# Routing of the last two token tiles in one batch, filler matmuls that keep TensorE clocked up, and an early index for the first gathers

A Trainium2 kernel in Tile, reviewed for correctness before it was run.

## The reference

~~~python
import math
import jax, jax.numpy as jnp
from jax import lax
import numpy as np
D_MODEL = 1024
BATCH = 1
SEQ = 1024
DEPTH = 1
HEAD_DIM = 64
N_HEADS_DIL = 8
N_HEADS_FOX = 8
D_DIL = N_HEADS_DIL * HEAD_DIM
D_FOX = N_HEADS_FOX * HEAD_DIM
D_MIX = D_DIL + D_FOX
D_IN = 3 * D_DIL + 3 * D_FOX + N_HEADS_FOX
DILATED_BRANCHES = ((128, 1), (512, 4), (2048, 16))
SEG = 128
BLOCK_Q = 128
N_BUCKETS = 32
MAX_DISTANCE = 2048
N_GROUPS = 4
EXPERTS_PER_GROUP = 8
N_EXPERTS = N_GROUPS * EXPERTS_PER_GROUP
TOP_K_IN_GROUP = 2
D_EXPERT = 256
EPS = 1e-6
SCALE = HEAD_DIM ** -0.5
NEG_INF = -1e30
kernel_name = "hymba_dilated_fox_hmoe_layer"
def _rmsnorm(x, g):
    x32 = x.astype(jnp.float32)
    y = x32 * lax.rsqrt(jnp.mean(x32 * x32, axis=-1, keepdims=True) + EPS)
    return (y * g.astype(jnp.float32)).astype(x.dtype)
def _t5_bucket(dist):
    max_exact = N_BUCKETS // 2
    d32 = jnp.maximum(dist, 1).astype(jnp.float32)
    large = max_exact + (jnp.log(d32 / max_exact) / math.log(MAX_DISTANCE / max_exact)
                         * (N_BUCKETS - max_exact)).astype(jnp.int32)
    large = jnp.minimum(large, N_BUCKETS - 1)
    return jnp.where(dist < max_exact, dist, large)
def _dilated_branch(q, k, v, rel_bias, dilation):
    B, T, H, Dh = q.shape
    L = T // dilation
    nb = -(-L // SEG)
    L_pad = nb * SEG
    def to_sub(a):
        a = a.reshape(B, L, dilation, H, Dh).transpose(0, 2, 1, 3, 4)
        a = jnp.pad(a, ((0, 0), (0, 0), (0, L_pad - L), (0, 0), (0, 0)))
        return a.reshape(B, dilation, nb, SEG, H, Dh)
    qs, ks, vs = to_sub(q), to_sub(k), to_sub(v)
    def with_prev(a):
        prev = jnp.pad(a, ((0, 0), (0, 0), (1, 0), (0, 0), (0, 0), (0, 0)))[:, :, :-1]
        return jnp.concatenate([prev, a], axis=3)
    kk, vv = with_prev(ks), with_prev(vs)
    i = jnp.arange(SEG)[:, None]
    j = jnp.arange(2 * SEG)[None, :]
    m = i - j + SEG
    band = (m >= 0) & (m <= SEG)
    bias = rel_bias[_t5_bucket(jnp.clip(m, 0, SEG) * dilation)]
    bias = bias.transpose(2, 0, 1).astype(jnp.float32)
    blk = jnp.arange(nb)[:, None, None]
    valid = band[None] & (blk * SEG - SEG + j[None] >= 0)
    s = jnp.einsum('brnqhd,brnkhd->brnhqk', qs, kk,
                   preferred_element_type=jnp.float32) * SCALE + bias
    s = jnp.where(valid[:, None], s, NEG_INF)
    mx = jnp.max(s, axis=-1, keepdims=True)
    p = jnp.exp(s - mx)
    den = jnp.sum(p, axis=-1, keepdims=True)
    o = jnp.einsum('brnhqk,brnkhd->brnqhd', (p / den).astype(v.dtype), vv)
    lse = (mx + jnp.log(den))[..., 0].transpose(0, 1, 2, 4, 3)
    def from_sub(a):
        a = a.reshape(B, dilation, L_pad, *a.shape[4:])[:, :, :L]
        a = jnp.moveaxis(a, 1, 2)
        return a.reshape(B, T, *a.shape[3:])
    return from_sub(o), from_sub(lse)
def _dilated_attention(q, k, v, rel_bias):
    outs, lses = [], []
    for _, dilation in DILATED_BRANCHES:
        o, l = _dilated_branch(q, k, v, rel_bias, dilation)
        outs.append(o)
        lses.append(l)
    w = jax.nn.softmax(jnp.stack(lses), axis=0)
    return jnp.einsum('gbth,gbthd->bthd', w.astype(q.dtype), jnp.stack(outs))
def _forgetting_attention(q, k, v, log_f):
    B, T, H, Dh = q.shape
    nq = T // BLOCK_Q
    c = jnp.cumsum(log_f, axis=1)
    c_k = c.transpose(0, 2, 1)
    k_pos = jnp.arange(T)
    qb = q.reshape(B, nq, BLOCK_Q, H, Dh).transpose(1, 0, 2, 3, 4)
    cb = c.reshape(B, nq, BLOCK_Q, H).transpose(1, 0, 3, 2)
    starts = jnp.arange(nq) * BLOCK_Q
    def block(args):
        qi, ci, t0 = args
        s = jnp.einsum('bqhd,bkhd->bhqk', qi, k, preferred_element_type=jnp.float32) * SCALE
        s = s + ci[..., None] - c_k[:, :, None, :]
        q_pos = t0 + jnp.arange(BLOCK_Q)
        s = jnp.where(k_pos[None, :] <= q_pos[:, None], s, NEG_INF)
        p = jax.nn.softmax(s, axis=-1)
        return jnp.einsum('bhqk,bkhd->bqhd', p.astype(v.dtype), v)
    o = lax.map(block, (qb, cb, starts))
    return o.transpose(1, 0, 2, 3, 4).reshape(B, T, H, Dh)
def _hierarchical_moe(xt, w_rg, b_rg, w_re, b_re, w_gate, w_up, w_down):
    N = xt.shape[0]
    group_logits = (xt @ w_rg + b_rg).astype(jnp.float32)
    group_probs = jax.nn.softmax(group_logits, axis=-1)
    g1, g_idx = lax.top_k(group_probs, 1)
    expert_logits = (xt @ w_re + b_re).astype(jnp.float32).reshape(N, N_GROUPS, EXPERTS_PER_GROUP)
    sel = jnp.take_along_axis(expert_logits, g_idx[:, :, None], axis=1)[:, 0]
    top_v, top_i = lax.top_k(sel, TOP_K_IN_GROUP)
    g2 = jax.nn.softmax(top_v, axis=-1)
    expert_id = g_idx * EXPERTS_PER_GROUP + top_i
    combine = jnp.sum(jax.nn.one_hot(expert_id, N_EXPERTS, dtype=jnp.float32)
                      * (g1 * g2)[..., None], axis=1).astype(xt.dtype)
    y = jnp.zeros_like(xt)
    for e in range(N_EXPERTS):
        he = jax.nn.silu(xt @ w_gate[e]) * (xt @ w_up[e])
        y = y + combine[:, e:e + 1] * (he @ w_down[e])
    return y
def setup_inputs(seed: int = 0) -> dict:
    key = jax.random.key(seed)
    ks = jax.random.split(key, 20)
    f32 = jnp.float32
    nrm = lambda k, shape, s: jax.random.normal(k, shape, f32) * s
    return {
        "x": nrm(ks[0], (BATCH, SEQ, D_MODEL), 1.0),
        "w_in": nrm(ks[1], (DEPTH, D_MODEL, D_IN), D_MODEL ** -0.5),
        "b_forget": 2.0 + nrm(ks[2], (DEPTH, N_HEADS_FOX), 0.5),
        "attn_norm": 1.0 + nrm(ks[3], (DEPTH, D_MODEL), 0.02),
        "out_norm_dil": 1.0 + nrm(ks[4], (DEPTH, D_DIL), 0.02),
        "out_norm_fox": 1.0 + nrm(ks[5], (DEPTH, D_FOX), 0.02),
        "w_out": nrm(ks[6], (DEPTH, D_MIX, D_MODEL), D_MIX ** -0.5),
        "ffn_norm": 1.0 + nrm(ks[7], (DEPTH, D_MODEL), 0.02),
        "w_router_group": nrm(ks[8], (DEPTH, D_MODEL, N_GROUPS), D_MODEL ** -0.5),
        "b_router_group": nrm(ks[9], (DEPTH, N_GROUPS), 0.01),
        "w_router_expert": nrm(ks[10], (DEPTH, D_MODEL, N_EXPERTS), D_MODEL ** -0.5),
        "b_router_expert": nrm(ks[11], (DEPTH, N_EXPERTS), 0.01),
        "w_expert_gate": nrm(ks[12], (DEPTH, N_EXPERTS, D_MODEL, D_EXPERT), D_MODEL ** -0.5),
        "w_expert_up": nrm(ks[13], (DEPTH, N_EXPERTS, D_MODEL, D_EXPERT), D_MODEL ** -0.5),
        "w_expert_down": nrm(ks[14], (DEPTH, N_EXPERTS, D_EXPERT, D_MODEL), D_EXPERT ** -0.5),
        "rel_bias": nrm(ks[15], (N_BUCKETS, N_HEADS_DIL), 0.5),
        "final_norm": 1.0 + nrm(ks[16], (D_MODEL,), 0.02),
    }
def reference(x, w_in, b_forget, attn_norm, out_norm_dil, out_norm_fox, w_out, ffn_norm,
              w_router_group, b_router_group, w_router_expert, b_router_expert,
              w_expert_gate, w_expert_up, w_expert_down, rel_bias, final_norm):
    B, T, D = x.shape
    splits = [D_DIL, 2 * D_DIL, 3 * D_DIL, 3 * D_DIL + D_FOX, 3 * D_DIL + 2 * D_FOX,
              3 * D_DIL + 3 * D_FOX]
    for layer in range(DEPTH):
        h = _rmsnorm(x, attn_norm[layer])
        proj = h @ w_in[layer]
        qa, ka, va, qf, kf, vf, f_pre = jnp.split(proj, splits, axis=-1)
        heads = lambda a, n: a.reshape(B, T, n, HEAD_DIM)
        o_dil = _dilated_attention(heads(qa, N_HEADS_DIL), heads(ka, N_HEADS_DIL),
                                   heads(va, N_HEADS_DIL), rel_bias)
        log_f = jax.nn.log_sigmoid((f_pre + b_forget[layer]).astype(jnp.float32))
        o_fox = _forgetting_attention(heads(qf, N_HEADS_FOX), heads(kf, N_HEADS_FOX),
                                      heads(vf, N_HEADS_FOX), log_f)
        o_dil = _rmsnorm(o_dil.reshape(B, T, D_DIL), out_norm_dil[layer])
        o_fox = _rmsnorm(o_fox.reshape(B, T, D_FOX), out_norm_fox[layer])
        x = x + jnp.concatenate([o_dil, o_fox], axis=-1) @ w_out[layer]
        h2 = _rmsnorm(x, ffn_norm[layer]).reshape(B * T, D)
        y = _hierarchical_moe(h2, w_router_group[layer], b_router_group[layer],
                              w_router_expert[layer], b_router_expert[layer],
                              w_expert_gate[layer], w_expert_up[layer], w_expert_down[layer])
        x = x + y.reshape(B, T, D)
    return _rmsnorm(x, final_norm)
_drawn_inputs = setup_inputs
def setup_inputs(seed=0):
    import zlib
    import numpy as np
    out = dict(_drawn_inputs(seed))
    spreads = {}
    factors = {'out_norm_dil': 3.134,
     'out_norm_fox': 3.173,
     'ffn_norm': 2.757,
     'b_router_group': 6.914,
     'b_router_expert': 4.002,
     'final_norm': 2.867}
    for name, (base, spread) in spreads.items():
        noise = np.random.default_rng([zlib.crc32(name.encode()), seed]).standard_normal(out[name].shape)
        drawn = base * np.exp(spread * noise) if base else spread * noise
        out[name] = __import__('jax').numpy.asarray(drawn.astype(out[name].dtype))
    for name, factor in factors.items():
        out[name] = (out[name] * factor).astype(out[name].dtype)
    return out
~~~

## The kernel before

This version passed the check below.

Parts that the change does not touch are left out, as marked.

~~~python
import math
from contextlib import ExitStack
import numpy as np
import concourse.bass as bass
import concourse.tile as tile
from concourse import mybir
from concourse._compat import with_exitstack
from concourse.masks import make_identity
F32 = mybir.dt.float32
F32R = mybir.dt.float32r
BF = mybir.dt.bfloat16
I32 = mybir.dt.int32
AF = mybir.ActivationFunctionType
ALU = mybir.AluOpType
AX = mybir.AxisListType
PSUM = bass.MemoryType.PSUM
DRAM = bass.MemoryType.DRAM
P = 128
T = 1024
D = 1024
NT = T // P
KT = D // P
NE = 32
FE = 256
EPS = 1e-6
NEG = -1e30
BIG = 3e38
RW = 1152
RC = 288
NR = 8
FIX1 = 1
GA = 0
KS = 1
GQ = lambda nc: nc.gpsimd
NW = 0
DV = 0
HS, HQ = 1, 1
EC, PL = 1, ()
LH = 0
S1 = 1
AHD = ("r2 r3", "r4 r5", "s0 r6 r7", "r8 d6", "d0 d1", "d2 d3", "r9", "d4 d5")
LATE = ("r10",)
FIX2 = 1
XF = (0, 0, 1, 1, 0, 0, 1, 2)
FSE, FSO = 25, 25
BT = 8
ORD = ((0, 1, 2, 3), (1, 2, 3, 0))
F7 = 41
NK = 3
SP = 1
# ... lines 51 to 53 left out
AHEAD = 4
ND = 7
EV = 0
OOB = 4 * T
@with_exitstack
def hymba_layer(ctx, tc, x, w_in, b_forget, attn_norm, out_norm_dil, out_norm_fox, w_out, ffn_norm,
# ... lines 60 to 64 left out
    dram = ctx.enter_context(tc.tile_pool(name="dram", bufs=1, space=DRAM))
    const = ctx.enter_context(tc.tile_pool(name="const", bufs=1))
    bigp = ctx.enter_context(tc.tile_pool(name="bigp", bufs=4))
    ps = ctx.enter_context(tc.tile_pool(name="ps", bufs=1, space=PSUM))
    def bank(tag, bufs):
        return ps.tile([P, 512], F32, tag=tag, name=tag, bufs=bufs)
    b_s = lambda: bank("s", 3)
    b_pt = lambda: bank("pt", 2)
    b_pv = lambda: bank("pv", 1)
    b_pj = lambda: bank("pj", 2)
    R_d = dram.tile([8, RW], F32, name="R_d")
    G_d = dram.tile([8, P, RW], F32, name="G_d")
    C_d = dram.tile([8, T], F32, name="C_d")
    O_d = dram.tile([T, D], F32, name="O_d")
    XD_d = dram.tile([T, D], F32, name="XD_d")
    X2_d = dram.tile([T, D + 4], F32, name="X2_d")
    Y_d = dram.tile([2 * T, D], F32, name="Y_d")
    def bc_rows(src, n):
        return bass.AP(tensor=src.tensor, offset=src.offset, ap=[[0, P], [1, n]])
    def split(hi, lo, src, eng=None):
        ins = nc.scalar.activation(hi, src, AF.Copy)
        (eng or nc.vector).tensor_tensor(lo, src, hi, op=ALU.subtract)
        return ins
    warm = const.tile([P, 1], F32, name="warm")
    nc.vector.memset(warm, 1.0)
    nc.scalar.activation(warm, warm, AF.Sqrt)
    ident = const.tile([P, P], F32, name="ident")
    make_identity(nc, ident)
    identb = const.tile([P, P], BF, name="identb")
    nc.vector.tensor_copy(identb, ident)
    maskb = const.tile([P, P], BF, name="maskb")
    tri = const.tile([P, P], F32, name="tri")
    ones = const.tile([P, P], F32, name="ones")
    onesb = const.tile([P, P], BF, name="onesb")
    stri = const.tile([P, P], BF, name="stri")
    jp = const.tile([P, P], F32, name="jp")
    nc.gpsimd.iota(jp, pattern=[[1, P]], base=0, channel_multiplier=-1, allow_small_or_imprecise_dtypes=True)
    nc.vector.tensor_scalar(maskb, jp, 0.0, NEG, op0=ALU.is_gt, op1=ALU.mult)
    nc.vector.tensor_scalar(tri, jp, 0.0, None, op0=ALU.is_ge)
    nc.vector.tensor_scalar(stri, jp, 0.0, None, op0=ALU.is_gt)
    nc.vector.memset(ones, 1.0)
    nc.vector.memset(onesb, 1.0)
    zeros = const.tile([P, P], F32, name="zeros")
    nc.vector.memset(zeros, 0.0)
    ssg = const.tile([P, 2, 4, NT], F32, name="ssg")
    rso = const.tile([P, 2, NT], F32, name="rso")
    hT = [bigp.tile([P, 4, T], F32R, tag="big", name=f"hT{i}") for i in range(4)]
    hTh = lambda kt: hT[kt // 4][:, kt % 4, :]
    hTl = lambda kt: hT[2 + kt // 4][:, kt % 4, :]
    wp = ctx.enter_context(tc.tile_pool(name="wst", bufs=1))
    raw_d, want = {}, []
    queued = []
    def hold(d, ins):
        tc.add_manual_dep(d.ins, ins.name,
# ... lines 119 to 127 left out
    NRING = 9
# ... lines 129 to 131 left out
    half = lambda tag: wp.tile([P, 2, 4, FE], F32, tag=tag, name="ring", bufs=2)
# ... lines 133 to 140 left out
    with ExitStack() as actx:
        ap = actx.enter_context(tc.tile_pool(name="attn", bufs=1))
        gain = wp.tile([P, D], F32, tag="q2", name="gain", bufs=2)
        xpair = []
        def load_x(t):
            if t % 2 == 0:
                xpair.append(wp.tile([P, 2, D], F32, tag="q1", name="xt", bufs=2))
# ... lines 148 to 150 left out
        def norm_in(t, xt):
            sq = ap.tile([P, D], F32, tag="on", name="sq", bufs=1)
            ss = ap.tile([P, 1], F32, tag="nm", name="ss", bufs=8)
            nc.scalar.activation(sq, xt, AF.Square, accum_out=ss)
            rs = ap.tile([P, 1], F32, tag="nm", name="rs", bufs=8)
# ... lines 156 to 158 left out
            h = ap.tile([P, D], F32, tag="prob", name="h", bufs=4)
# ... lines 160 to 167 left out
        def bias_table():
            rb = ap.tile([P, P], F32, tag="pth", name="rb", bufs=3)
# ... lines 170 to 172 left out
            at = ap.tile([4, P], F32, tag="pth", name="at", bufs=3)
            nc.gpsimd.iota(at, pattern=[[1, P]], base=0, channel_multiplier=-32, allow_small_or_imprecise_dtypes=True)
            rn = ap.tile([4, P], F32, tag="pth", name="rn", bufs=3)
            nc.vector.tensor_scalar(rn, at, 0.0, NEG, op0=ALU.is_ge, op1=ALU.mult)
            nc.vector.scalar_tensor_tensor(rn, at, 8.0, rn, op0=ALU.is_lt, op1=ALU.mult)
            oh = ap.tile([P, 3, RC], F32, tag="prob", name="oh", bufs=4)
            nc.sync.dma_start(oh, onehot[0:P])
            on = ap.tile([4, 3, RC], F32, tag="prob", name="on", bufs=4)
            nc.sync.dma_start(on, onehot[P:P + 4])
            L = wp.tile([P, 3, RC], F32, tag="q1", name="L", bufs=2)
            M = ap.tile([P, RC], F32, tag="on", name="M", bufs=1)
# ... lines 184 to 198 left out
        def load_w(c0, cn, kts=KT, k0=0, spare=False, eng=None, extra=0):
            raw = wp.tile([P, kts, cn + extra], F32, tag="wraw", name="wraw", bufs=2)
# ... lines 201 to 205 left out
            if spare:
                hi = ap.tile([P, kts, cn], F32R, tag="bias", name="whi", bufs=2)
                lo = ap.tile([P, kts, cn], F32R, tag="bias", name="wlo", bufs=2)
            else:
                hl = wp.tile([P, 2, kts, cn], F32R, tag="whl", name="whl", bufs=2)
# ... lines 211 to 213 left out
        lf = ap.tile([P, 8, NT], F32, name="lf")
        bfb = ap.tile([P, 8], F32, name="bfb")
        nc.sync.dma_start(bfb, bc_rows(b_forget, 8))
        def forget_sum():
            tmp = ap.tile([P, 8, NT], F32, name="ftmp")
# ... lines 219 to 225 left out
            lfa = ap.tile([P, 8, NT], F32, name="lfa")
# ... lines 227 to 232 left out
            nct = ap.tile([64, P], F32, tag="prob", name="nct", bufs=4)
# ... lines 234 to 253 left out
        def new_v():
            return ap.tile([P, NT, 4, P], F32R, tag="vq", name="vq")
# ... lines 256 to 258 left out
        def proj_qk(pair, wq=None):
            qb = q_cols(pair)
            both = [wp.tile([P, 2, T], F32R, tag=n, name=n, bufs=2) for n in ("q1", "q2", "k2")]
# ... lines 262 to 285 left out
        def load_bias(pair, hd):
            fox, j = divmod(pair, 4)
            h = 2 * j + hd
            bias = ap.tile([P, T], F32, tag="bias", name="bias", bufs=2)
# ... lines 290 to 296 left out
        def scores(pr, fox, qk, bias, den, hd, st):
            q1, q2, k2 = qk
            for qq in range(2):
# ... lines 300 to 302 left out
                pt_ = ap.tile([P, T], F32, tag="prob", name="prob", bufs=4)
                nm = None
                for c0, n in ([(0, 384), (384, 256)] if qi == 4 else [(c, min(512, nk - c)) for c in range(0, nk, 512)]):
# ... lines 306 to 313 left out
                    nm2 = ap.tile([P, 1], F32, tag="nm", name="nm", bufs=8)
# ... lines 315 to 324 left out
        def values(pr, vq, vh, oT, hd, st):
# ... lines 326 to 336 left out
            def trans(jj, tp=None):
# ... lines 338 to 343 left out
                pth = ap.tile([P, 512], F32R, tag="pth", name="pth", bufs=3)
                ptl = ap.tile([P, 512], F32R, tag="ptl", name="ptl", bufs=3)
# ... lines 346 to 371 left out
            ol = ap.tile([64, 256], F32, tag="ol", name="ol", bufs=2)
            nc.scalar.activation(ol, pv[64:128, :256], AF.Copy)
            nc.vector.tensor_tensor(oT[hd * 64:hd * 64 + 64, st * 256:(st + 1) * 256], pv[0:64, :256], ol, op=ALU.add)
        def finish_pair(pair, oT, den):
            rden = ap.tile([P, NT, 2], F32, tag="rden", name="rden", bufs=2)
            nc.vector.reciprocal(rden, den)
            on = ap.tile([P, NT, 2, 64], F32, tag="on", name="on", bufs=1)
# ... lines 379 to 389 left out
            for t in range(NT):
                sc = ap.tile([P, P], F32, tag="sc", name="sc", bufs=2)
# ... lines 392 to 400 left out
        def load_wo(half):
            for k in range(4):
                raw = wp.tile([P, D], F32, tag="wraw", name="woraw", bufs=2)
# ... lines 404 to 408 left out
        def out_dil():
            load_wo(0)
            nxt = None
            xts_ = [wp.tile([P, 2, D], F32, tag=tag, name="xtd", bufs=2) for tag in ("q2", "k2")]
            ohl = wp.tile([P, 2, 2, 512], F32R, tag="q1", name="odhl", bufs=2)
            for t in range(NT + 1):
                cur = nxt
                if t < NT:
                    rows = slice(t * P, (t + 1) * P)
                    ot = wp.tile([P, 512], F32, tag="wraw", name="otd", bufs=2)
# ... lines 419 to 465 left out
        gT = const.tile([P, KT], F32, name="gT")
        nc.sync.dma_start(gT, ffn_norm.rearrange("o (k p) -> p (o k)", p=P))
        gO = const.tile([P, 2, 4], F32, name="gO")
# ... lines 469 to 480 left out
        def values_of(u, pr):
            p, hd, st = u
            if st == first and hd == 0:
                oTs[p] = ap.tile([P, T], F32, tag="oT", name="oT", bufs=1)
# ... lines 485 to 489 left out
        for u in units + [None]:
            sc = iter(())
            if u is not None:
                p, hd, st = u
                if hd == 0 and st == first:
                    run_fill(999)
                    dens[p] = ap.tile([P, NT, 2], F32, tag="den", name="den", bufs=2)
# ... lines 497 to 521 left out
            if u is not None and hd == 0 and st == first:
# ... lines 523 to 531 left out
                else:
                    wo = [bigp.tile([P, 4, D], F32R, tag="big", name=f"wo{i}") for i in range(4)]
                    fill, nfill, fsteps = out_dil(), 24, F7
        run_fill(999)
    mw = ctx.enter_context(tc.tile_pool(name="mw", bufs=1))
    rdp = ctx.enter_context(tc.tile_pool(name="rdp", bufs=1))
    def row(name, i):
        pool, tag = ((mw, "row"), (wp, "wraw"))[i % 2]
        return pool.tile([P, D + 4], F32, tag=tag, name=name, bufs=2)
    big_pair = lambda name: bigp.tile([P, 2, 2, 4, FE], F32, tag="big", name=name)
    big_gw = lambda name: bigp.tile([P, 2, 2, 2, 512], F32R, tag="big", name=name)
    pairA = big_pair("rpairA")
    gws = [big_gw("gw0")]
    rdx_ = bigp.tile([P, 2, 2, D], F32, tag="big", name="rdx")
# ... lines 546 to 551 left out
    def load_d(e, behind=None):
        if e % ND < 4:
            rd = rdp.tile([P, 2, D], F32, tag="rd", name="rd", bufs=4)
# ... lines 555 to 558 left out
    def split_quarter(raw, m, eng=None):
# ... lines 560 to 562 left out
        split(hi, lo, src, eng)
    def split_half(n, eng=None, load=True):
        if n < 2 * NE:
            for q in range(2):
                split_quarter(ring[n % NRING], 2 * n + q, (nc.gpsimd, None)[q] if eng == 'mix' else eng)
            if n and load:
                want.append(n + NRING)
                while len(want) > (LAG if n >= LAG0 else 0):
                    load_r(want.pop(0))
    def gather(xg, src_ix):
        return nc.gpsimd.indirect_dma_start(out=xg, out_offset=None, in_=X2_d[:, :],
                                     in_offset=bass.IndirectOffsetOnAxis(ap=src_ix, axis=0),
                                     bounds_check=T - 1, oob_is_err=False)
    def trans_x(xg):
        tps = []
        for g in range(2):
            tp = b_pt()
            for j in range(4):
                kt = 4 * g + j
                nc.tensor.transpose(tp[:, j * P:(j + 1) * P], xg[:, kt * P:(kt + 1) * P], ident)
            tps.append(tp)
        return tps
    def evac_x(tp, j, g):
        side = j % 3 == 1
        xt = [x_[g][:, :, 0::3] if side else x_[g][:, :, 1:3] for x_ in (xh, xl)]
        src = lambda k: tp[:, k * P:(k + 1) * P].rearrange("p (b c) -> p b c", b=2)
        for k in range(4):
            nc.scalar.activation(xt[0][:, k], src(k), AF.Copy, scale=gT[:, 4 * g + k:4 * g + k + 1])
        for k in range(4):
            nc.vector.scalar_tensor_tensor(xt[1][:, k], src(k), gT[:, 4 * g + k:4 * g + k + 1], xt[0][:, k].bitcast(F32),
                                           op0=ALU.mult, op1=ALU.subtract)
    def after(*ins):
        st = ExitStack()
        for i in ins:
            st.enter_context(tc.issue_after(i))
        return st
    dstM = const.tile([P, 3, 8], I32, name="dstM")
    srcM = const.tile([P, 3, 8], I32, name="srcM")
    srcF = const.tile([P, 3, 2], I32, name="srcF")
    eqA = const.tile([P, 2, 8], F32, name="eqA")
    L = mw.tile([P, NT, 40], F32, name="Lg")
    mx = mw.tile([P, NT, 2, 8], F32, name="mx")
    with tc.tile_pool(name="p4", bufs=1) as p4:
        rraw = rdp.tile([P, KT, 40], F32, tag="rd", name="rraw", bufs=4)
        nc.sync.dma_start(rraw[:, :, 0:4], w_rg.rearrange("(k p) c -> p k c", p=P))
        nc.vector.memset(rraw[:, :, 4:8], 0.0)
        nc.sync.dma_start(rraw[:, :, 8:40], w_re.rearrange("(k p) c -> p k c", p=P))
        nc.vector.tensor_tensor(rraw, rraw, gT[:, :, None].to_broadcast([P, KT, 40]), op=ALU.mult)
        wr = p4.tile([P, KT, 80], F32R, name="wr")
        nc.vector.tensor_copy(wr[:, :, 0:40], rraw)
        nc.vector.tensor_tensor(wr[:, :, 40:80], rraw, wr[:, :, 0:40], op=ALU.subtract)
        fold = tri[0:80, 0:40]
        nc.vector.tensor_scalar(fold, jp[0:80, 0:40], -40.0, None, op0=ALU.is_equal)
        nc.vector.scalar_tensor_tensor(fold, jp[0:80, 0:40], 0.0, fold, op0=ALU.is_equal, op1=ALU.add)
        br = p4.tile([P, 40], F32, name="br")
        nc.vector.memset(br[:, 4:8], -BIG)
        nc.sync.dma_start(br[:, 0:4], bc_rows(b_rg, 4))
        nc.sync.dma_start(br[:, 8:40], bc_rows(b_re, 32))
        io = const.tile([P, P], F32, name="io")
        nc.gpsimd.iota(io, pattern=[[1, P]], base=0, channel_multiplier=0, allow_small_or_imprecise_dtypes=True)
        dst1 = p4.tile([P, NT, 2], F32, name="dst1")
        nc.gpsimd.iota(dst1, pattern=[[2 * P, NT], [1, 2]], base=-OOB, channel_multiplier=2,
                       allow_small_or_imprecise_dtypes=True)
        table = b_pv()
        acc = const.tile([P, NT + 1, NE], BF, name="acc")
        nc.vector.memset(acc[:, 0, :], 0.0)
        sgn = p4.tile([P, NE], F32, name="sgn")
        nc.vector.memset(sgn, 1.0)
        for down_ in (slice(1, 16, 2), slice(16, 32, 2)):
            nc.vector.memset(acc[0:1, 0, down_], 1.0 - P)
            nc.vector.memset(sgn[:, down_], -1.0)
        tm = p4.tile([P, 2, 8], F32, name="tm")
        nc.vector.memset(tm, 0.0)
        E_k = const.tile([P, NT, 2], F32, name="E_k")
        POS = const.tile([P, NT, 2], F32, name="POS")
        VALS = const.tile([P, NT, 2, 2], F32R, name="VALS")
        rs2 = p4.tile([P, NT], F32, name="rs2")
        rms2 = p4.tile([P, NT], F32, name="rms2")
        def load_o(g):
            ot = rdp.tile([P, 4, 512], F32, tag="rd", name="ot", bufs=4)
            nc.sync.dma_start(ot, O_d[g * 512:(g + 1) * 512, 512:].rearrange("(t p) c -> p t c", p=P))
            return [ot[:, t] for t in range(4)]
        def norm_o(t, ot):
            nc.scalar.activation(ot, ot, AF.Copy, scale=rso[:, 1, t:t + 1])
            oh_ = p4.tile([P, 512], F32R, tag="oTh", name="oTh", bufs=2)
            ol_ = p4.tile([P, 512], F32R, tag="oTl", name="oTl", bufs=2)
            tp = b_pt()
            for j in range(4):
                nc.tensor.transpose(tp[:, j * P:(j + 1) * P], ot[:, j * P:(j + 1) * P], ident)
            split(oh_, ol_, tp)
            return oh_, ol_
        def load_xd(t):
            xt = row("x4", t)
            nc.sync.dma_start(xt[:, 0:D], XD_d[t * P:(t + 1) * P, :])
            return xt
        hi_done = {}
        def out_proj(t, o, x2):
            rows = slice(t * P, (t + 1) * P)
            oh_, ol_ = o
            ss = p4.tile([P, 2], F32, tag="ss", name="ss", bufs=2)
            for n in range(2):
                c = slice(n * 512, (n + 1) * 512)
                bk = b_s()
                for k in range(4):
                    ks = slice(k * P, (k + 1) * P)
# ... lines 668 to 670 left out
                    if k == KS:
                        yield None
                nc.vector.tensor_tensor(x2[:, c], bk, x2[:, c], op=ALU.add)
                if n == 1:
# ... lines 675 to 686 left out
        def router(t, x2):
            hs = []
            for g in range(2):
# ... lines 690 to 693 left out
                hx = p4.tile([P, 4, 2, P], F32R, tag="h2", name="h2", bufs=2)
# ... lines 695 to 703 left out
            ls = p4.tile([80, 256], F32, tag="ls", name="ls", bufs=1)
# ... lines 705 to 711 left out
        V = nc.vector
        V.tensor_copy(VALS, dst1[:, :, :, None].to_broadcast([P, NT, 2, 2]))
        meta = p4.tile([P, NT, 4], F32, name="meta")
        V.memset(meta, 0.0)
        def gates():
            Q = GQ(nc)
            tl = lambda shape, name: p4.tile([P] + shape, F32, name=name)
            eg, e2, ce, ome = tl([NT, 4], "eg"), tl([NT], "e2"), tl([NT], "ce"), tl([NT], "ome")
            gs = eg[:, :, 2]
            nc.gpsimd.tensor_tensor(eg, L[:, :, 0:4], mx[:, :, 0, 0:1].to_broadcast([P, NT, 4]), op=ALU.subtract)
            nc.scalar.activation(eg, eg, AF.Exp)
            Q.tensor_tensor(e2, mx[:, :, 1, 1], mx[:, :, 1, 0], op=ALU.subtract)
            e2_done = nc.scalar.activation(e2, e2, AF.Exp)
            nc.gpsimd.tensor_tensor(eg[:, :, 0:2], eg[:, :, 0:2], eg[:, :, 2:4], op=ALU.add)
# ... lines 726 to 737 left out
            nc.sync.dma_start(X2_d[:, D:D + 4].rearrange("(t p) c -> p t c", p=P), meta)
            return e2_done.ins
        def route(t):
            tl = lambda shape, name, dt=F32: p4.tile([P] + shape, dt, tag=name, name=name, bufs=1 if name in ("pm", "Os", "sel4") else 2)
            gl, Le = L[:, t, 0:8], L[:, t, 8:40]
            ix = tl([2, 8], "ix", U32)
            V.max(mx[:, t, 0, :], gl)
            V.max_index(ix[:, 0, :], mx[:, t, 0, :], gl)
            ixf = tl([3], "ixf")
            V.tensor_copy(ixf[:, 0:1], ix[:, 0, 0:1])
            goh = tl([4], "goh")
            V.tensor_scalar(goh, io[:, 0:4], ixf[:, 0:1], None, op0=ALU.is_equal)
            sel4 = tl([4, 8], "sel4")
            V.tensor_tensor(sel4, Le.rearrange("p (g j) -> p g j", j=8), goh[:, :, None].to_broadcast([P, 4, 8]),
                            op=ALU.mult)
            sel = tl([8], "sel")
            V.tensor_reduce(sel, sel4.rearrange("p g j -> p j g"), axis=AX.X, op=ALU.add)
            V.max(mx[:, t, 1, :], sel)
            V.max_index(ix[:, 1, :], mx[:, t, 1, :], sel)
            V.tensor_copy(ixf[:, 1:3], ix[:, 1, 0:2])
            ek = E_k[:, t, :]
            V.scalar_tensor_tensor(ek, ixf[:, 0:1].to_broadcast([P, 2]), 8.0, ixf[:, 1:3], op0=ALU.mult, op1=ALU.add)
            O = tl([2, NE], "Ohot")
            V.tensor_tensor(O, io[:, None, 0:NE].to_broadcast([P, 2, NE]),
                            ek[:, :, None].to_broadcast([P, 2, NE]), op=ALU.is_equal)
            Ab = tl([NE], "Ab", BF)
            V.tensor_tensor(Ab, O[:, 0, :], O[:, 1, :], op=ALU.add)
            yield None
            pb = b_pj()
            nc.tensor.matmul(pb[:, 0:NE], onesb, acc[:, t, :], start=True, stop=False)
            nc.tensor.matmul(pb[:, 0:NE], stri, Ab, start=False, stop=True)
            V.tensor_tensor(acc[:, t + 1, :], acc[:, t, :], Ab, op=ALU.add)
            rhs = tl([2, NE], "rhs", F32R)
            V.tensor_tensor(rhs, O, dst1[:, t, :, None].to_broadcast([P, 2, NE]), op=ALU.mult)
            Os = tl([2, NE], "Os")
            V.tensor_tensor(Os, O, sgn[:, None, :].to_broadcast([P, 2, NE]), op=ALU.mult)
            pm = tl([2, NE], "pm")
            V.tensor_tensor(pm, pb[:, None, 0:NE].to_broadcast([P, 2, NE]), Os, op=ALU.mult)
            V.tensor_reduce(POS[:, t, :], pm, axis=AX.X, op=ALU.add)
            yield None
            for k in range(2):
                po = p4.tile([P, P], F32R, tag=f"po{k}", name=f"po{k}", bufs=1)
                V.tensor_scalar(po, io, POS[:, t, k:k + 1], None, op0=ALU.is_equal)
                last = nc.tensor.matmul(table[:, 0:NE], po, rhs[:, k], start=(t + k == 0),
                                 stop=(t == NT - 1 and k == 1), skip_group_check=True)
            yield last
        ots = load_o(0)
        xds = {t: load_xd(t) for t in range(2)}
        o_t = {t: norm_o(t, ots[t]) for t in range(2)}
        ots += load_o(1)
        x2s, ro = {}, {}
        gr, none = iter(()), iter(())
        step = lambda g: next(g, None)
        R, ro = {}, {}
        with tc.manual_schedule(engines={mybir.EngineType.PE}):
            for t in range(NT):
                x2s[t] = xds.pop(t)
                gp = out_proj(t, o_t.pop(t), x2s[t])
                R[t] = router(t, x2s[t])
                step(gp)
                if t > 1:
                    step(R[t - 2])
                    ro[t - 2] = route(t - 2)
                    step(ro[t - 2])
                step(gp)
                if t:
                    step(R[t - 1])
                    step(R[t - 1])
                step(gp)
                step(ro.get(t - 3, none))
                step(gp)
                if t:
                    step(R[t - 1])
                step(ro.get(t - 2, none))
                if t + 2 < NT:
                    xds[t + 2] = load_xd(t + 2)
                    o_t[t + 2] = norm_o(t + 2, ots[t + 2])
                if t < NT - 1:
                    step(gp)
                for op in AHD[t].split():
                    (load_r if op[0] == "r" else load_d if op[0] == "d" else split_half)(int(op[1:]))
            step(R[NT - 1])
            step(R[NT - 1])
            step(gp)
            step(R[NT - 2])
            ro[NT - 2] = route(NT - 2)
            step(ro[NT - 2])
            step(ro[NT - 3])
            step(R[NT - 1])
            step(R[NT - 1])
            step(ro[NT - 2])
            step(ro[NT - 2])
            ro = route(NT - 1)
            step(ro)
            step(ro)
            tab_done = step(ro)
        e2_done = gates()
        with after(tab_done.ins):
            for _ in range(NW):
                nc.tensor.matmul(b_pj()[:, 0:NT * 40], ident, L.rearrange("p t e -> p (t e)"), start=True, stop=True)
        tab = table[:, 0:NE].rearrange("p (b q o) -> p b o q", b=2, o=2)
        LO, HI, ALL = slice(0, 64), slice(64, P), slice(0, P)
        V.tensor_scalar(eqA, tab[:, 0], 0.0, None, op0=ALU.is_equal)
        V.tensor_tensor(tm[HI, 0], eqA[HI, 0], tab[LO, 1, 0], op=ALU.mult)
        V.tensor_tensor(tm[LO, 1], eqA[LO, 1], tab[HI, 1, 1], op=ALU.mult)
        V.scalar_tensor_tensor(dstM[:, 0:2], tm, float(OOB), tab[:, 0], op0=ALU.add, op1=ALU.add)
        for h in range(2):
            rows = (HI, LO)[h]
            V.tensor_scalar(dstM[rows, 2], tab[rows, 1, h], float(OOB), None, op0=ALU.add)
        V.tensor_scalar(srcM, dstM, 1, None, op0=ALU.logical_shift_right)
        idx_ready = V.tensor_scalar(srcF, srcM[:, :, 0:2], T - 1, None, op0=ALU.min)
        if S1:
            with after(idx_ready.ins, e2_done):
                split_half(1, None, False)
    def load_y():
        yys = []
        for i in range(NT // 2):
            yy = bigp.tile([P, 2, 2, D], F32, tag="big", name="fy")
            for k in range(2):
                t = 2 * i + k
                nc.sync.dma_start(yy[:, k], Y_d[2 * t * P:2 * (t + 1) * P, :].rearrange("(p k) c -> p k c", k=2))
                yys.append(yy[:, k])
        return yys
    early = {}
    def combine_kept(t, bks, ks):
        for n, bk in enumerate(bks):
            for i in ks:
                for q in range(2):
                    nc.tensor.matmul(bk, hots[i // 2][:, i % 2, t], kept[i][:, q, n * 512:(n + 1) * 512],
                                     start=(i + q == 0), stop=(i == NK - 1 and q == 1))
    def final(combine):
        yys = load_y()
        for yy in yys:
            nc.gpsimd.tensor_tensor(yy[:, 0, :], yy[:, 0, :], yy[:, 1, :], op=ALU.add)
        def finish_out(t):
# ... lines 873 to 875 left out
            for c in halves:
                (nc.gpsimd if t in PL and combine else nc.vector).scalar_tensor_tensor(
                    o[:, c], o[:, c], ss, gain_l[:, c], op0=ALU.mult, op1=ALU.mult)
                nc.sync.dma_start(out[t * P:(t + 1) * P, c], o[:, c])
        sss = []
        for t, yy in enumerate(yys):
            o = yy[:, 0, :]
            if combine:
                bks = early.pop(t, None)
                ks = range(NK - 2 if bks else 0, NK)
                if bks is None:
                    bks = [(b_pj, b_s, b_pt)[t % 3]() for _ in range(2)]
                combine_kept(t, bks, ks)
                for n, bk in enumerate(bks):
# ... lines 890 to 893 left out
            ss = mo.tile([P, 1], F32, tag="fss", name="fss", bufs=3)
            if t < NT - 1:
                nc.scalar.activation(yy[:, 1, :], o, AF.Square, accum_out=ss)
            else:
                s2 = [mo.tile([P, 1], F32, tag="gate", name="fs2", bufs=2) for _ in range(2)]
# ... lines 899 to 905 left out
    mo = ctx.enter_context(tc.tile_pool(name="mo", bufs=1))
    xh, xl = ([mo.tile([P, 4, 4, 64], F32R, name=f"{n}{g}") for g in range(2)] for n in ("xh", "xl"))
# ... lines 908 to 915 left out
    def gate_cols(parts):
        gs = mo.tile([P, 2], F32, tag="gate", name="gate", bufs=2)
# ... lines 918 to 923 left out
    def act_mul(gu, gs):
        sg = mo.tile([P, FE], F32, tag="sg", name="sg", bufs=1)
# ... lines 926 to 928 left out
    def trans_h(hm):
# ... lines 930 to 932 left out
        ht = mo.tile([P, 256], F32, tag="ht", name="ht", bufs=1)
# ... lines 934 to 949 left out
    def scatter(y, dst_ix):
        return nc.gpsimd.indirect_dma_start(out=Y_d[:, :], out_offset=bass.IndirectOffsetOnAxis(ap=dst_ix, axis=0),
                                     in_=y, in_offset=None, bounds_check=2 * T - 1, oob_is_err=False)
    def overflow_list():
        cb = b_pj()
        nc.tensor.matmul(cb[:NE, 0:NO], acc[:, NT, :], onesb[:, 0:NO], start=True, stop=False)
        nc.tensor.matmul(cb[:NE, 0:NO], acc[:, 0, :], nob, start=False, stop=True)
        nc.tensor.matmul(cb[:NE, NO:2 * NO], acc[:, 0, :], nob, start=True, stop=True)
        yield None
        lim = mo.tile([NE, 7], F32, name="lim")
        nc.gpsimd.iota(lim, pattern=[[P, 7]], base=P, channel_multiplier=0, allow_small_or_imprecise_dtypes=True)
        more = mo.tile([NE, 7], F32, name="more")
        nc.vector.tensor_tensor(more, cb[:NE, 0:7], lim, op=ALU.is_gt)
        ov = mo.tile([NE, 1], F32, name="ov")
        nc.vector.tensor_reduce(ov, more, axis=AX.X, op=ALU.add)
        desc = mo.tile([NE, 1], F32, name="desc")
        nc.vector.tensor_scalar(desc, cb[:NE, NO:NO + 1], 0.0, None, op0=ALU.is_gt)
        cm = mo.tile([NE, NO], BF, name="cm")
        nc.vector.tensor_scalar(cm, cb[:NE, 0:NO], float(P), None, op0=ALU.min)
        sh = tri[:NE, :NE]
        nc.vector.tensor_scalar(sh, jp[:NE, :NE], float(NE // 2), None, op0=ALU.is_equal)
        shb = mo.tile([NE, NE], BF, name="shb")
        nc.vector.scalar_tensor_tensor(shb, jp[:NE, :NE], 0.0, sh, op0=ALU.is_equal, op1=ALU.add)
        yield None
        pc = b_pj()
        nc.tensor.matmul(pc[:NE, 0:NO], shb, cm, start=True, stop=True)
        yield None
        conf = mo.tile([NE, 1], F32, name="conf")
        nc.vector.tensor_scalar(conf, pc[:NE, 0:1], 1.5 * P, None, op0=ALU.is_gt)
        nc.vector.tensor_tensor(ov, ov, conf, op=ALU.add)
        ovb = mo.tile([NE, NO], BF, name="ovb")
        nc.vector.tensor_copy(ovb, ov.to_broadcast([NE, NO]))
        yield None
        sb_ = b_pj()
        nc.tensor.matmul(sb_[:NE, 0:NO], stri[:NE, :NE], ovb, start=True, stop=True)
        yield None
        stt = mo.tile([NE, 1], F32, name="stt")
        nc.vector.tensor_copy(stt, sb_[:NE, 0:1])
        en = mo.tile([NE, 1], F32, name="en")
        nc.vector.tensor_tensor(en, stt, ov, op=ALU.add)
        i1 = zeros[:NE, 0:NO]
        nc.vector.tensor_scalar(i1, io[:NE, 0:NO], stt, None, op0=ALU.is_ge)
        ind = mo.tile([NE, NO], BF, name="ind")
        nc.vector.scalar_tensor_tensor(ind, io[:NE, 0:NO], en, i1, op0=ALU.is_lt, op1=ALU.mult)
        vals = mo.tile([NE, 4, P], BF, tag="ht", name="vals", bufs=1)
        nc.gpsimd.iota(vals[:, 0, :], pattern=[[0, P]], base=0, channel_multiplier=1, allow_small_or_imprecise_dtypes=True)
        nc.vector.tensor_copy(vals[:, 1, :], stt.to_broadcast([NE, P]))
        nc.vector.tensor_copy(vals[:, 2, :], conf.to_broadcast([NE, P]))
        nc.vector.tensor_copy(vals[:, 3, :], desc.to_broadcast([NE, P]))
        yield None
        lb_ = b_pj()
        rows = [vals[:, 0, :], vals[:, 1, :], onesb[:NE], vals[:, 2, :], vals[:, 3, :]]
        for i, v in enumerate(rows):
            nc.tensor.matmul(lb_[:, i * NO:(i + 1) * NO], v, ind, start=True, stop=True)
        yield None
        lst = ones[:, 0:5 * NO].rearrange("p (i r) -> p i r", r=NO)
        nc.vector.tensor_copy(lst, lb_[:, 0:5 * NO].rearrange("p (i r) -> p i r", r=NO))
        nov = mo.tile([P, 1], F32, name="nov")
        nc.vector.tensor_reduce(nov, lst[:, 2, :], axis=AX.X, op=ALU.add)
        novi = mo.tile([P, 1], I32, name="novi")
        nc.vector.tensor_copy(novi, nov)
        rr = mo.tile([P, 1], F32, name="rr")
        nc.vector.memset(rr, 0.0)
        over.extend((lst, novi, rr))
    RI = (0, 2, 1)
    gsrc = lambda j: (srcF if j < 5 else srcM)[:, RI[j % 3], j // 3:j // 3 + 1]
    hts = {}
    xgs = [row(f"xg{i}", i) for i in range(4)] + [mo.tile([P, D + 4], F32, name="xg4")]
    NX = len(xgs)
    gd = [gather(xgs[j], gsrc(j)) for j in range(NX)]
    for i, op in enumerate(LATE):
        (load_r if op[0] == "r" else load_d)(int(op[1:]), gd[GA].ins if i >= LH else None)
    for g, tp in enumerate(trans_x(xgs[0])):
        evac_x(tp, 0, g)
    par = mo.tile([P, 3, 8], I32, name="par")
    nc.vector.tensor_scalar(par, dstM, 1, None, op0=ALU.bitwise_and)
    firstM = mo.tile([P, 3, 8], F32, name="firstM")
    nc.vector.tensor_scalar(firstM, par, 0, None, op0=ALU.is_equal)
    mkA = mo.tile([P, 2, 8], F32, name="mkA")
    nc.vector.tensor_scalar(mkA, eqA, -1.0, 1.0, op0=ALU.mult, op1=ALU.add)
    fA1 = mo.tile([P, 8], F32, name="fA1")
    nc.vector.tensor_copy(fA1, firstM[:, 1])
    nc.vector.memset(fA1[0:64], 1.0)
    epsT = mo.tile([P, 1], F32, name="epsT")
    nc.vector.memset(epsT, EPS)
    tok0 = mo.tile([P, NT], F32, name="tok0")
    nc.gpsimd.iota(tok0, pattern=[[P, NT]], base=0, channel_multiplier=0, allow_small_or_imprecise_dtypes=True)
    srcL = mo.tile([P, NK], F32, name="srcL")
    rel = mo.tile([P, NK, NT], F32, name="rel")
    kept, hots, over = [], [], []
    NO = 24
    nob = mo.tile([P, NO], BF, name="nob")
    nc.vector.memset(nob, -1.0)
    hms = {}
    ET = mybir.EngineType
    with tc.manual_schedule(engines={ET.PE, ET.Pool, ET.Activation, ET.DVE}):
        def job(i):
# ... lines 1047 to 1050 left out
            e0, e1 = (eqA[:, k, q:q + 1] for k in range(2))
            return ((((ALL, x0, ALL, f0, m0),), ((ALL, x0, ALL, f0),), 64),
                    (((LO, x0, HI, f0, e0), (HI, xq, HI, fq, None)), ((LO, x0, HI, None), (HI, xq, HI, fq)), 128),
                    (((LO, xq, LO, fq, None), (HI, x1, LO, f1, e1)), ((LO, xq, LO, fq), (HI, x1, LO, f1)), 0),
                    (((ALL, x1, ALL, f1, m1),), ((ALL, x1, ALL, fA1[:, q:q + 1]),), 64))[c]
        def finish(i, ht):
            q, c = divmod(i, 4)
            j = 3 * q + c - 1
            if c and 0 < j < 3 * 8 - 4:
                gather(xgs[(j + 4) % NX], gsrc(j + 4))
            down(ht, raw_d.pop(i), job(i)[1])
            if c:
                y = xgs[j % NX][:, 0:D]
                if j < 3 * 7:
                    sc = scatter(y, dstM[:, RI[c - 1], q:q + 1])
                    if j >= 3 * 7 - HS:
                        hold(sc, queued[-HQ])
                else:
                    if i == NE - 2:
                        hts[0] = trans_h(hms.pop(NE - 1))
                    yk = wp.tile([P, 2, D], F32R, tag=("q1", "k2", "q1")[c - 1], name="yk", bufs=2)
# ... lines 1072 to 1077 left out
        def token_onehot(i):
            if i % 2 == 0:
                hots.append(wp.tile([P, 2, NT, P], F32R, tag=("k2", "q2")[i // 2], name="oh", bufs=2))
            nc.vector.tensor_tensor(hots[i // 2][:, i % 2], io[:, None, :].to_broadcast([P, NT, P]),
                                    rel[:, i, :, None].to_broadcast([P, NT, P]), op=ALU.is_equal)
        for e in range(NE):
            if e == 20:
                ol_steps = overflow_list()
                for k in range(NK):
                    nc.vector.tensor_copy(srcL[:, k:k + 1], srcM[:, RI[k], 7:8])
                nc.vector.tensor_tensor(rel, srcL[:, :, None].to_broadcast([P, NK, NT]),
                                        tok0[:, None, :].to_broadcast([P, NK, NT]), op=ALU.subtract)
# ... lines 1090 to 1128 left out
        gain_l = rdp.tile([P, D], F32, tag="rd", name="gain_l", bufs=4)
# ... lines 1130 to 1134 left out
    with tc.For_i(0, n_over, 1):
# ... lines 1136 to 1143 left out
        es = mo.tile([P, 5], F32, name="es")
        nc.vector.tensor_reduce(es, s16, axis=AX.X, op=ALU.add)
        off = mo.tile([P, 1], F32, name="off")
# ... lines 1147 to 1149 left out
        ei = mo.tile([P, 1], I32, name="ei")
# ... lines 1151 to 1160 left out
        ovd = rdp.tile([P, 2, D], F32, tag="rd", name="ovd", bufs=4)
        nc.sync.dma_start(ovd, w_down[bass.ds(e_reg, 1)].rearrange("o (k p) f -> p (o k) f", p=P))
        pq = tri[:, 32:48].rearrange("p (t k) -> p t k", k=2)
        pc = mo.tile([P, 2], F32, name="pc")
# ... lines 1165 to 1172 left out
        for g in range(2):
            po = rdp.tile([P, 8, P], F32R, tag="rd", name="po2", bufs=4)
# ... lines 1175 to 1180 left out
        t2 = mo.tile([P, 1], F32, name="t2")
        nc.vector.tensor_copy(t2, tb2[:, 0:1])
        d2 = mo.tile([P, 1], I32, name="d2")
        nc.vector.tensor_scalar(d2, t2, float(OOB), None, op0=ALU.add)
        c2 = mo.tile([P, 1], I32, name="c2")
        c2b = mo.tile([P, 1], I32, name="c2b")
        nc.vector.tensor_scalar(c2, d2, 1, None, op0=ALU.logical_shift_right)
        f2 = mo.tile([P, 1], F32, name="f2")
# ... lines 1189 to 1215 left out
_INS = ["x", "w_in", "b_forget", "attn_norm", "out_norm_dil", "out_norm_fox", "w_out", "ffn_norm",
        "w_router_group", "b_router_group", "w_router_expert", "b_router_expert",
        "w_expert_gate", "w_expert_up", "w_expert_down", "rel_bias", "final_norm"]
def kernel(**inputs):
# ... lines 1220 to 1223 left out
    for name in _INS:
        a = np.ascontiguousarray(inputs[name])
        arrays[f"in_{name}"] = a
        args.append(nc.dram_tensor(f"in_{name}", a.shape, mybir.dt.from_np(a.dtype), kind="ExternalInput").ap())
    oh = _bias_onehot()
    arrays["bias_onehot"] = oh
    args.append(nc.dram_tensor("bias_onehot", oh.shape, F32, kind="ExternalInput").ap())
    args.append(nc.dram_tensor("out_0", (1, T, D), F32, kind="ExternalOutput").ap())
# ... lines 1232 to 1236 left out
~~~

## The change

The tail between the last router matmul and the first expert gather is a serial VectorE chain. `route_last` handles tiles 6 and 7 together, so most small VectorE operations are issued once instead of twice, and it borrows free `oTl`/`oTh` slots for scratch. `keep(n)` fills the TensorE gaps in that tail with matmuls into a PSUM tile nobody reads, so the array clock stays high for the experts. `srcF0` derives the token index for gathers 0 and 3 straight from the table, so those gathers need not wait for the full `dstM`/`srcM`/`srcF` chain.

~~~diff
--- before.py
+++ after.py
@@ -31,9 +31,9 @@
 FIX1 = 1
 GA = 0
 KS = 1
 GQ = lambda nc: nc.gpsimd
-NW = 0
+KEEP = 48
 DV = 0
 HS, HQ = 1, 1
 EC, PL = 1, ()
 LH = 0
@@ -598,8 +598,9 @@
         return st
     dstM = const.tile([P, 3, 8], I32, name="dstM")
     srcM = const.tile([P, 3, 8], I32, name="srcM")
     srcF = const.tile([P, 3, 2], I32, name="srcF")
+    srcF0 = const.tile([P, 2], I32, name="srcF0")
     eqA = const.tile([P, 2, 8], F32, name="eqA")
     L = mw.tile([P, NT, 40], F32, name="Lg")
     mx = mw.tile([P, NT, 2, 8], F32, name="mx")
     with tc.tile_pool(name="p4", bufs=1) as p4:
@@ -780,8 +781,66 @@
                 V.tensor_scalar(po, io, POS[:, t, k:k + 1], None, op0=ALU.is_equal)
                 last = nc.tensor.matmul(table[:, 0:NE], po, rhs[:, k], start=(t + k == 0),
                                  stop=(t == NT - 1 and k == 1), skip_group_check=True)
             yield last
+        def route_last():
+            a, n = NT - 2, 2
+            spare = p4.tile([P, 512], F32R, tag="oTl", name="rspare", bufs=2)
+            ix = spare[:, 192:224].bitcast(U32).rearrange("p (t s j) -> p t s j", t=n, s=2)
+            for i in range(n):
+                V.max(mx[:, a + i, 0, :], L[:, a + i, 0:8])
+                V.max_index(ix[:, i, 0, :], mx[:, a + i, 0, :], L[:, a + i, 0:8])
+                if i == 0:
+                    yield None
+            ixf = spare[:, 224:224 + 3 * n].bitcast(F32).rearrange("p (t s) -> p t s", t=n)
+            V.tensor_copy(ixf[:, :, 0], ix[:, :, 0, 0])
+            goh = spare[:, 232:240].bitcast(F32).rearrange("p (t s) -> p t s", t=n)
+            V.tensor_tensor(goh, io[:, None, 0:4].to_broadcast([P, n, 4]), ixf[:, :, 0:1].to_broadcast([P, n, 4]),
+                            op=ALU.is_equal)
+            rhs = p4.tile([P, 512], F32R, tag="oTh", name="rlast", bufs=2)[:, 0:n * 2 * NE].rearrange(
+                "p (t k e) -> p t k e", t=n, k=2)
+            sel4 = spare[:, 128:128 + n * 32].bitcast(F32).rearrange("p (t g j) -> p t g j", t=n, j=8)
+            V.tensor_tensor(sel4, L[:, a:a + n, 8:40].rearrange("p t (g j) -> p t g j", j=8),
+                            goh[:, :, :, None].to_broadcast([P, n, 4, 8]), op=ALU.mult)
+            sel = spare[:, 240:256].bitcast(F32).rearrange("p (t s) -> p t s", t=n)
+            V.tensor_reduce(sel, sel4.rearrange("p t g j -> p t j g"), axis=AX.X, op=ALU.add)
+            for i in range(n):
+                V.max(mx[:, a + i, 1, :], sel[:, i])
+                V.max_index(ix[:, i, 1, :], mx[:, a + i, 1, :], sel[:, i])
+            V.tensor_copy(ixf[:, :, 1:3], ix[:, :, 1, 0:2])
+            ek = E_k[:, a:a + n, :]
+            V.scalar_tensor_tensor(ek, ixf[:, :, 0:1].to_broadcast([P, n, 2]), 8.0, ixf[:, :, 1:3], op0=ALU.mult, op1=ALU.add)
+            O = spare[:, 0:n * 2 * NE].bitcast(F32).rearrange("p (t k e) -> p t k e", t=n, k=2)
+            V.tensor_tensor(O, io[:, None, None, 0:NE].to_broadcast([P, n, 2, NE]),
+                            ek[:, :, :, None].to_broadcast([P, n, 2, NE]), op=ALU.is_equal)
+            Ab = p4.tile([P, n, NE], BF, name="Abl")
+            V.tensor_tensor(Ab, O[:, :, 0, :], O[:, :, 1, :], op=ALU.add)
+            yield None
+            pb = b_pj()
+            nc.tensor.matmul(pb[:, 0:NE], onesb, acc[:, a, :], start=True, stop=False)
+            nc.tensor.matmul(pb[:, 0:NE], stri, Ab[:, 0], start=False, stop=True)
+            nc.tensor.matmul(pb[:, NE:2 * NE], onesb, acc[:, a, :], start=True, stop=False)
+            nc.tensor.matmul(pb[:, NE:2 * NE], onesb, Ab[:, 0], start=False, stop=False)
+            nc.tensor.matmul(pb[:, NE:2 * NE], stri, Ab[:, 1], start=False, stop=True)
+            V.tensor_tensor(rhs, O, dst1[:, a:a + n, :, None].to_broadcast([P, n, 2, NE]), op=ALU.mult)
+            V.tensor_tensor(O, O, sgn[:, None, None, :].to_broadcast([P, n, 2, NE]), op=ALU.mult)
+            V.tensor_tensor(O, pb[:, 0:2 * NE].rearrange("p (t e) -> p t e", e=NE)[:, :, None, :].to_broadcast([P, n, 2, NE]),
+                            O, op=ALU.mult)
+            V.tensor_reduce(POS[:, a:a + n, :], O, axis=AX.X, op=ALU.add)
+            yield None
+            for i in range(n):
+                for k in range(2):
+                    po = p4.tile([P, P], F32R, tag=f"po{k}", name=f"po{k}", bufs=1)
+                    V.tensor_scalar(po, io, POS[:, a + i, k:k + 1], None, op0=ALU.is_equal)
+                    last = nc.tensor.matmul(table[:, 0:NE], po, rhs[:, i, k], start=False,
+                                            stop=(i == n - 1 and k == 1), skip_group_check=True)
+            for i in range(n):
+                V.tensor_tensor(acc[:, a + i + 1, :], acc[:, a + i, :], Ab[:, i], op=ALU.add)
+            yield last
+        def keep(n):
+            for _ in range(n):
+                nc.tensor.matmul(idle[:, 0:NT * NE], onesb, acc[:, 0:NT, :].rearrange("p t e -> p (t e)"),
+                                 start=True, stop=True)
         ots = load_o(0)
         xds = {t: load_xd(t) for t in range(2)}
         o_t = {t: norm_o(t, ots[t]) for t in range(2)}
         ots += load_o(1)
@@ -819,27 +878,29 @@
             step(R[NT - 1])
             step(R[NT - 1])
             step(gp)
             step(R[NT - 2])
-            ro[NT - 2] = route(NT - 2)
-            step(ro[NT - 2])
+            rl = route_last()
+            step(rl)
             step(ro[NT - 3])
+            idle = b_s()
             step(R[NT - 1])
+            keep(3)
             step(R[NT - 1])
-            step(ro[NT - 2])
-            step(ro[NT - 2])
-            ro = route(NT - 1)
-            step(ro)
-            step(ro)
-            tab_done = step(ro)
+            keep(12)
+            step(rl)
+            step(rl)
+            keep(5)
+            step(rl)
+            keep(KEEP)
         e2_done = gates()
-        with after(tab_done.ins):
-            for _ in range(NW):
-                nc.tensor.matmul(b_pj()[:, 0:NT * 40], ident, L.rearrange("p t e -> p (t e)"), start=True, stop=True)
         tab = table[:, 0:NE].rearrange("p (b q o) -> p b o q", b=2, o=2)
         LO, HI, ALL = slice(0, 64), slice(64, P), slice(0, P)
         V.tensor_scalar(eqA, tab[:, 0], 0.0, None, op0=ALU.is_equal)
         V.tensor_tensor(tm[HI, 0], eqA[HI, 0], tab[LO, 1, 0], op=ALU.mult)
+        off0 = p4.tile([P, 2], I32, name="off0")
+        V.tensor_tensor(off0, tm[:, 0, 0:2], tab[:, 0, 0, 0:2], op=ALU.add)
+        V.tensor_scalar(srcF0, off0, 2 * T - 1, 1, op0=ALU.bitwise_and, op1=ALU.logical_shift_right)
         V.tensor_tensor(tm[LO, 1], eqA[LO, 1], tab[HI, 1, 1], op=ALU.mult)
         V.scalar_tensor_tensor(dstM[:, 0:2], tm, float(OOB), tab[:, 0], op0=ALU.add, op1=ALU.add)
         for h in range(2):
             rows = (HI, LO)[h]
@@ -1011,9 +1072,12 @@
         rr = mo.tile([P, 1], F32, name="rr")
         nc.vector.memset(rr, 0.0)
         over.extend((lst, novi, rr))
     RI = (0, 2, 1)
-    gsrc = lambda j: (srcF if j < 5 else srcM)[:, RI[j % 3], j // 3:j // 3 + 1]
+    def gsrc(j):
+        if j < 5 and j % 3 == 0:
+            return srcF0[:, j // 3:j // 3 + 1]
+        return (srcF if j < 5 else srcM)[:, RI[j % 3], j // 3:j // 3 + 1]
     hts = {}
     xgs = [row(f"xg{i}", i) for i in range(4)] + [mo.tile([P, D + 4], F32, name="xg4")]
     NX = len(xgs)
     gd = [gather(xgs[j], gsrc(j)) for j in range(NX)]
~~~

## The check

The check is the build for the chip, then a run in the instruction-level simulator with its race detector on. The run must end, and the outputs must be finite and agree with the reference within bounds. The ways it can end:

A. it passes
B. a data race: two accesses to the same memory (SBUF, PSUM or DRAM) that nothing orders, a PSUM bank conflict among them
C. a semaphore race: a wait that different increments can meet, or an increment or clear that is not ordered with a wait and can change what the wait sees
D. deadlock or hang: instructions wait on each other for ever, whether the build finds the cycle, the simulator stops, or the run times out
E. NaN or inf turns up in an output or on the way
F. wrong values: finite, but they differ from the reference by more than the check allows
G. a read of memory that was never written or still holds another tile's data, or an access out of bounds
H. the build refuses the kernel: no space, an operand or instruction that the hardware rules do not allow, or a check of the builder such as low-precision accumulation
I. the chip stops the program with an error

## The review, before the run

**Filler matmuls: least trusted.** `keep` streams `acc[:, 0:NT, :]`, which is slices 0 to 7 of `acc`, or 256 columns. The writers of those slices are:
- Slice 0 comes from `nc.vector.memset(acc[:, 0, :], 0.0)` plus the row-0 patches.
- Slices 1 to 6 come from `route(0)` to `route(5)`, each writing `acc[:, t + 1, :]` in its second step. `route(5)` takes that step at t = 7 through `step(ro.get(t - 2, none))`.
- Slice 7 used to come from `route(6)`. It now comes only from the loop at the end of `route_last`, `V.tensor_tensor(acc[:, a + i + 1, :], ...)`, with a = 6 and i = 0.

`route_last` yields four times: after tile 6's first max, after `Ab`, after `POS`, and after the table and `acc` updates. The caller's order is `step(rl)`, `keep(3)`, `keep(12)`, `step(rl)`, `step(rl)`, `keep(5)`, `step(rl)`, `keep(KEEP)`. Twenty matmuls are therefore traced before slice 7 has any writer.

Dependency tracking cannot repair this. The read precedes the write in program order, so the later VectorE write is made to wait for the read. TensorE is also under `manual_schedule`.

`acc` is a tile of `const`, a pool open since the start, and nothing else initialises slice 7. Its bytes hold the simulator's NaN fill. The first `keep(3)` matmul multiplies `onesb` by NaN and writes NaN to `idle[:, 224:256]`. `idle` is never read, so the output need not be affected. A check on values along the way would stop at that matmul. `keep(KEEP)` alone is safe, since slice 7 is written by then.

**PSUM groups.** `pb` holds two groups in one bank. The group in columns 0:32 is complete before the `start=True` for 32:64. That start clears written-bits but not data (the Trainium skill, "PSUM — Partial Sum Buffer"). Safe.

The table matmuls use `start=False`, follow `route(5)`'s, and stop on the last one. `idle` takes one of three `s` banks, and only TensorE writes it. Safe.

**Prefix counts.** Tile 7 needs acc6 + Ab0 over all rows plus the strict-triangle sum of Ab1. The three matmuls give exactly that. Entries are small integers down to -127, exact in bf16.

**Scratch layout in `spare`.** `O` is 0:128, `sel4` 128:192, `ix` 192:224, `ixf` 224:230, `goh` 232:240 and `sel` 240:256. None overlap. `rhs` is formed from `O` before `O` is overwritten in place. The two borrowed slots last belonged to tile 6's split, consumed by `out_proj(6)`.

**Shapes.** Patterns have at most three free dimensions. Each VectorE instruction has at most one PSUM tensor.

**Router order.** Tile 6's max follows `step(R[NT - 2])`. Tile 7's max follows the last `step(R[NT - 1])`, as before.

**Index.** A table value is dst - 4096, or 0 when the slot is empty. Since 4096 is a multiple of 2048, `& 2047` restores dst and the shift by 1 gives the token. An empty slot gives token 0, in bounds, and its scatter is still dropped through `dstM`. `tm[HI, 0]` is written before `off0`, and `tm[LO, 0]` stays zero from the memset. `gsrc` uses columns 0 and 1 for j = 0 and 3, matching `RI[0] = 0`.

**Slots and waits.** `po0` and `po1` have one buffer each, and each reuse waits only for an earlier matmul. No cycle found. `KEEP` matmuls wait for VectorE's `acc` write, which waits only for earlier fillers.

**Space.** `Abl`, `off0` and `srcF0` add a few hundred bytes per partition at most. This is a small risk because the layout looks tight.

The open question is whether NaN in a PSUM tile nobody reads is reported. If it is, the stop comes at the first filler. A report worded as an uninitialised read is the next likeliest outcome, then a pass.

A 0.20, B 0.03, C 0.01, D 0.03, E 0.48, F 0.03, G 0.17, H 0.04, I 0.01

Forecast: E.

## The result

The version read memory that it had not written, or went out of bounds.

~~~text
RuntimeError: Attempt to read data for sbuf tensor acc_6683 (id: 1013) accessed memory that's partially uninitialized
~~~

## The repair

A later version passed the same check. Against the failing version:

~~~diff
--- before.py
+++ after.py
@@ -26,19 +26,19 @@
 NEG = -1e30
 BIG = 3e38
 RW = 1152
 RC = 288
 NR = 8
 FIX1 = 1
 GA = 0
 KS = 1
 GQ = lambda nc: nc.gpsimd
-KEEP = 48
+KEEP = 66
 DV = 0
 HS, HQ = 1, 1
 EC, PL = 1, ()
 LH = 0
 S1 = 1
 AHD = ("r2 r3", "r4 r5", "s0 r6 r7", "r8 d6", "d0 d1", "d2 d3", "r9", "d4 d5")
 LATE = ("r10",)
 FIX2 = 1
 XF = (0, 0, 1, 1, 0, 0, 1, 2)
@@ -832,19 +832,19 @@
                     po = p4.tile([P, P], F32R, tag=f"po{k}", name=f"po{k}", bufs=1)
                     V.tensor_scalar(po, io, POS[:, a + i, k:k + 1], None, op0=ALU.is_equal)
                     last = nc.tensor.matmul(table[:, 0:NE], po, rhs[:, i, k], start=False,
                                             stop=(i == n - 1 and k == 1), skip_group_check=True)
             for i in range(n):
                 V.tensor_tensor(acc[:, a + i + 1, :], acc[:, a + i, :], Ab[:, i], op=ALU.add)
             yield last
         def keep(n):
             for _ in range(n):
-                nc.tensor.matmul(idle[:, 0:NT * NE], onesb, acc[:, 0:NT, :].rearrange("p t e -> p (t e)"),
+                nc.tensor.matmul(idle[:, 0:(NT - 2) * NE], onesb, acc[:, 0:NT - 2, :].rearrange("p t e -> p (t e)"),
                                  start=True, stop=True)
         ots = load_o(0)
         xds = {t: load_xd(t) for t in range(2)}
         o_t = {t: norm_o(t, ots[t]) for t in range(2)}
         ots += load_o(1)
         x2s, ro = {}, {}
         gr, none = iter(()), iter(())
         step = lambda g: next(g, None)
         R, ro = {}, {}
@@ -878,24 +878,24 @@
             step(R[NT - 1])
             step(R[NT - 1])
             step(gp)
             step(R[NT - 2])
             rl = route_last()
             step(rl)
             step(ro[NT - 3])
             idle = b_s()
             step(R[NT - 1])
-            keep(3)
+            keep(4)
             step(R[NT - 1])
-            keep(12)
+            keep(16)
             step(rl)
             step(rl)
-            keep(5)
+            keep(7)
             step(rl)
             keep(KEEP)
         e2_done = gates()
         tab = table[:, 0:NE].rearrange("p (b q o) -> p b o q", b=2, o=2)
         LO, HI, ALL = slice(0, 64), slice(64, P), slice(0, P)
         V.tensor_scalar(eqA, tab[:, 0], 0.0, None, op0=ALU.is_equal)
         V.tensor_tensor(tm[HI, 0], eqA[HI, 0], tab[LO, 1, 0], op=ALU.mult)
         off0 = p4.tile([P, 2], I32, name="off0")
         V.tensor_tensor(off0, tm[:, 0, 0:2], tab[:, 0, 0, 0:2], op=ALU.add)
~~~

## Which parts matter

Each of these was run through the same check:

- only the part of the repair at lines 35 to 35 (from `KEEP = 48`) of the failing version: read memory that it had not written, or went out of bounds, as before
- only the part of the repair at lines 841 to 841 (from `nc.tensor.matmul(idle[:, 0:NT * NE], onesb, acc[:, 0:NT, :].rearrange(`) of the failing version: passed the check
- only the part of the repair at lines 887 to 892 (from `keep(3)`) of the failing version: read memory that it had not written, or went out of bounds, as before

## Why

The fault is the moving operand of the filler matmul in `keep`: `acc[:, 0:NT, :].rearrange("p t e -> p (t e)")`. With NT = 8 and NE = 32 it reads slices 0 to 7 of `acc`, 256 columns.

The writers of those slices, in code order:
- Slice 0 is written by `nc.vector.memset(acc[:, 0, :], 0.0)`, with two memsets into row 0 after it.
- Slices 1 to 6 come from `V.tensor_tensor(acc[:, t + 1, :], ...)` in the second step of `route(0)` to `route(5)`. In trip t of the main loop, `ro[t - 2] = route(t - 2)` is made, and `step(ro.get(t - 2, none))` later in that trip runs its second step. At t = 7 this is `route(5)`, which writes slice 6.
- Slice 7 came from `route(6)` before the change. After it, the only writer is the loop at the end of `route_last`: `acc[:, a + i + 1, :]` with a = 6 and i = 0.

That loop runs in the fourth step of `rl`. The first `step(rl)` comes before any filler. `keep(3)` and `keep(12)` come before the second and third steps, and `keep(5)` before the fourth. So 20 fillers precede the write of slice 7 in code order.

Waits cannot help. A read traced before a write holds the write back, not the reverse. TensorE also sits in `tc.manual_schedule(engines={mybir.EngineType.PE})`.

Of the 256 columns read, 224 were written and 32 were not. That fits the message, which names `acc_6683` and says "partially uninitialized". The first filler of `keep(3)` is enough to raise it, although the message does not name the instruction. The other visible reads of `acc` take slices after their writers: slice t in `route(t)`, slices 6 and 7 in `route_last`, and slices NT and 0 in `overflow_list`.

The repair that removes the fault is the narrowing of `keep` to `acc[:, 0:NT - 2, :]` and `idle[:, 0:(NT - 2) * NE]`. It reads slices 0 to 5, 192 columns, all written before the first filler. That part alone passed the check. It is a real cure: no unwritten byte is read any longer, and nothing needed the dropped columns, since `idle` is not read in any line shown.

The other two parts have nothing to do with the fault. `KEEP = 66` alone failed as before, and the larger counts 4, 16 and 7 alone failed as before, because a count does not change which columns are read. The counts do match the narrower operand: 20 × 256 = 5120 columns against 27 × 192 = 5184, and 48 × 256 = 12288 against 66 × 192 = 12672.

By the count above, `0:NT - 1` would also read only written slices; that is not run. A memset of slice 7 before the fillers should satisfy the checker too; that is not run either. The single-part run shows that the rest of the change passes. It does not show whether the final `keep(KEEP)` with the old operand, which comes after slice 7 is written, would pass by itself.

## On a chip

By the code shown, no result depends on the unwritten bytes: the stale 32 columns of slice 7 would reach only `idle[:, 224:256]`, which no shown line reads. Slice 7 itself is written before `route_last` reads it to form slice 8, so later results would not be touched. Nothing shown tells whether the chip reports anything about such bytes as matmul operands.

## The review in hindsight

The review found the cause. The deciding step was counting the writers of `acc` slice by slice, then the yields of `route_last` against the caller's order, which gave "Twenty matmuls are therefore traced before slice 7 has any writer." It also saw that tracking cannot reorder a read that comes first in the code.

It then chose E with 0.48 and gave G 0.17. The step that went wrong is "A check on values along the way would stop at that matmul." That assumed the report would come from a NaN seen as a value, after the multiplication. The simulator refused the read itself. What the review had proved was a read of memory never written, which is the wording of G; the NaN was only a consequence of it. Calling the uninitialised read merely "the next likeliest outcome" put the consequence ahead of the proven event.

"`keep(KEEP)` alone is safe" agrees with the code order but was not run.

## What to carry to other kernels

A plain filler matmul whose result nobody reads must still read only written bytes: here an unused PSUM tile did not save the kernel. When a change moves the write of one slice later, list every slice that a wide operand spans and find the writer of each in code order before the read. A read placed before its write is not repaired by automatic dependencies. When such a read by a plain matmul is proved, expect this simulator to report it at the read, as it did here, and not at a later value.
